# A change to a kernel

A Trainium2 kernel in raw Bass. Each change is traced through the code before it is run; then its result is given, and at the end why.

## The inputs

From the reference program:

~~~python
D_MODEL = 1024
BATCH = 1
SEQ = 256
DEPTH = 2
DEC_BATCH = 1
DEC_SEQ = 1024
PAST_LEN = 256
GRID_W = 64
N_HEADS = 16
HEAD_DIM = D_MODEL // N_HEADS
WIN_H = 8
WIN_W = 16
Q_BW = WIN_W
KEY_BW = 2 * WIN_W
CTX_QBLOCK = 128
D_FF = ((8 * D_MODEL // 3 + 255) // 256) * 256
N_BANDS = 16
PE_DIM = 1 + 2 * N_BANDS
FILT_W = 64
MOD_SHIFT = 0.05
DECAY_MIN = math.log(1e2) / 1.5
DECAY_MAX = math.log(1e2) / 0.3
N_HY = (DEPTH + 1) // 2
N_NA = DEPTH // 2
ALPHA = (2 * DEPTH) ** 0.25
BETA = (8 * DEPTH) ** -0.25
LN_EPS = 1e-5
kernel_name = "hyena_natten_deepnorm_dit_step"
_drawn_inputs = setup_inputs
def setup_inputs(seed: int = 0) -> dict:
    key = jax.random.key(seed)
    ks = iter(jax.random.split(key, 40))
    f32 = jnp.float32
    def nrm(shape, scale):
        return jax.random.normal(next(ks), shape, f32) * scale
    D = D_MODEL
    return {
        "x_prompt": nrm((BATCH, SEQ, D), 1.0),
        "x_sample": nrm((DEC_BATCH, DEC_SEQ, D), 1.0),
        "cache_k": nrm((DEC_BATCH, N_NA, N_HEADS, PAST_LEN, HEAD_DIM), 1.0),
        "cache_v": nrm((DEC_BATCH, N_NA, N_HEADS, PAST_LEN, HEAD_DIM), 1.0),
        "c": nrm((DEC_BATCH, D), 1.0),
        "c_ctx": nrm((D,), 1.0),
        "ada_w": nrm((DEPTH, D, 6 * D), 0.5 * D ** -0.5),
        "ada_b": nrm((DEPTH, 6 * D), 0.02),
        "ln1_g": 1.0 + nrm((DEPTH, D), 0.02),
        "ln1_b": nrm((DEPTH, D), 0.02),
        "ln2_g": 1.0 + nrm((DEPTH, D), 0.02),
        "ln2_b": nrm((DEPTH, D), 0.02),
        "ffn_w_in": nrm((DEPTH, D, 2 * D_FF), D ** -0.5),
        "ffn_w_out": nrm((DEPTH, D_FF, D), BETA * D_FF ** -0.5),
        "hy_w_in": nrm((N_HY, D, 3 * D), D ** -0.5),
        "hy_sconv_w": nrm((N_HY, 3, 3 * D), 3 ** -0.5),
        "hy_sconv_b": nrm((N_HY, 3 * D), 0.02),
        "hy_pe_w1": nrm((N_HY, PE_DIM, FILT_W), PE_DIM ** -0.5),
        "hy_pe_b1": nrm((N_HY, FILT_W), 0.02),
        "hy_pe_w2": nrm((N_HY, FILT_W, FILT_W), FILT_W ** -0.5),
        "hy_pe_b2": nrm((N_HY, FILT_W), 0.02),
        "hy_pe_w3": nrm((N_HY, FILT_W, 2 * D), FILT_W ** -0.5),
        "hy_sin_freq": 1.0 + nrm((N_HY, 2, FILT_W), 0.1),
        "hy_decay": jax.random.uniform(next(ks), (N_HY, 2 * D), f32, DECAY_MIN, DECAY_MAX),
        "hy_bias": nrm((N_HY, D), 1.0),
        "hy_w_out": nrm((N_HY, D, D), BETA * D ** -0.5),
        "na_w_qkv": nrm((N_NA, D, 3 * D), D ** -0.5),
        "na_rpb": nrm((N_NA, N_HEADS, 2 * WIN_H - 1, 2 * WIN_W - 1), 0.1),
        "na_w_out": nrm((N_NA, D, D), BETA * D ** -0.5),
    }
def setup_inputs(seed=0):
    import zlib
    import numpy as np
    out = dict(_drawn_inputs(seed))
    spreads = {}
    factors = {'cache_k': 8.0, 'cache_v': 7.547, 'na_rpb': 64.0}
    for name, (base, spread) in spreads.items():
        noise = np.random.default_rng([zlib.crc32(name.encode()), seed]).standard_normal(out[name].shape)
        drawn = base * np.exp(spread * noise) if base else spread * noise
        out[name] = __import__('jax').numpy.asarray(drawn.astype(out[name].dtype))
    for name, factor in factors.items():
        out[name] = (out[name] * factor).astype(out[name].dtype)
    return out
~~~

## The kernel

This version passes the check below. Parts that the changes do not touch are left out, as marked.

~~~python
import concourse.bass as bass
from concourse import mybir
from collections import namedtuple
from contextlib import ExitStack
import math
import numpy as np
F32 = mybir.dt.float32
F32R = mybir.dt.float32r
BF16 = mybir.dt.bfloat16
ALU = mybir.AluOpType
ACT = mybir.ActivationFunctionType
AX = mybir.AxisListType
D = 1024
KT = D // 128
LS, LP = 1024, 256
TOK = LS + LP
CHUNKS = ((0, 512), (512, 1024), (1024, TOK))
PARTS = ((0, LS), (LS, TOK))
DFF = 2816
FC = DFF // 256
# ... lines 21 to 34 left out
E_IN, E_FWD, E_INV, E_OUT, E_FFN, E_QKV = 24, 9, 16, 8, 6 * FC, 24
def hyena_natten_step(nc, t):
    ctx = ExitStack()
    with ctx:
        names = [0]
        def sb(name, shape, dt=F32, where=ctx):
            names[0] += 1
            return where.enter_context(nc.sbuf_tensor(f"{name}_{names[0]}", shape, dt))
        def sem(name, where=ctx):
            names[0] += 1
            if where is ctx:
                return ctx.enter_context(nc.semaphore(f"{name}_{names[0]}"))
# ... lines 47 to 65 left out
        mod = sb("mod", [128, 100, 2])
# ... lines 67 to 91 left out
        def at(c, i=None, n=0):
            return c if i is None or n == 0 else i * n + c
# ... lines 94 to 97 left out
        def split_hi(act, c, i=None, n=0, width=1024, used=None):
            s = c % 2
            act.wait_ge(w_loaded[s], at(16 * (c // 2) + 16, i, 8 * n))
            if used is not None:
# ... lines 102 to 105 left out
        def split_lo(pool, c, i=None, n=0, width=1024):
            s = c % 2
            pool.wait_ge(w_hi, at(c + 1, i, n))
            pool.tensor_tensor(wl[:, s, 0:width], raw[:, s, 0:width], wh[:, s, 0:width].bitcast(F32),
                               ALU.subtract).then_inc(w_split, 1)
# ... lines 111 to 122 left out
        def modulation(dve, done, layer, sc, sh, ln):
            m0 = layer * 48
            scale, shift = mod[:, m0 + sc * 8:m0 + sc * 8 + 8, :], mod[:, m0 + sh * 8:m0 + sh * 8 + 8, :]
            dve.tensor_scalar(aff[:, 0, :, :], scale, 1.0, None, ALU.add).then_inc(done, 1)
            dve.wait_ge(done, 1)
            if ln is None:
# ... lines 129 to 138 left out
        e0 = 0
        t_h, t_l = [x[:, :, :].rearrange("p k t -> p (k t)").rearrange("p (n d) -> p n d", n=10) for x in (a_h, a_l)]
        psum = ExitStack()
        banks = psum.enter_context(nc.psum_tensor("ps_front", [128, 4096], F32))
        with stage() as st:
# ... lines 144 to 214 left out
            def bank(s):
                return pg[0][:, s % 3 * 512:s % 3 * 512 + 512]
# ... lines 217 to 334 left out
            def _(pool):
# ... lines 336 to 380 left out
                split_lo(pool, ei)
                split_lo(pool, ei + 1)
                for k in range(0, KT, 2):
                    x_low(k)
                for i in range(4):
                    for j in range(5 if i == 3 else 6):
                        split_lo(pool, ei + 2 + j, i, 6)
            @block.scalar
            def _(act):
# ... lines 390 to 413 left out
                def odd_half(s):
# ... lines 415 to 417 left out
                    act.activation(odd[s % 2], bank(s)[:, 256:512], ACT.Copy).then_inc(odd_ok, 1)
# ... lines 419 to 513 left out
            def _(dve):
# ... lines 515 to 560 left out
                def combine(s):
# ... lines 562 to 565 left out
                    even = bank(s)[:, 0:256]
# ... lines 567 to 584 left out
                for s in range(40):
# ... lines 586 to 590 left out
                    if s == LAST_ROW + 1:
# ... lines 592 to 594 left out
                        dve.tensor_tensor(mod[:, 0:E_PE, :], pe_ad.rearrange("p (a b) -> p a b", b=2),
                                          adab[:, 0:E_PE].unsqueeze(2).to_broadcast([128, E_PE, 2]), ALU.add)
                        dve.tensor_tensor(mod[:, E_PE:16, :], acc_e[:, :, :],
# ... lines 598 to 622 left out
                for i in range(4):
                    for cc in range(2):
# ... lines 625 to 659 left out
                        if i == 3 and cc == 0:
                            dve.wait_ge(ad_ok, 48)
                            dve.tensor_tensor(mod[:, 16:40, :], acc_a[:, :, :],
                                              adab[:, 16:40].unsqueeze(2).to_broadcast([128, 24, 2]), ALU.add)
            @block.tensor
            def _(pe):
# ... lines 666 to 698 left out
                def transform(s):
# ... lines 700 to 709 left out
                    for side in range(2):
                        for k in range(ntaps):
                            blk = (side * ntaps + k) * 128
                            for term, (w, x) in enumerate(((wh_j, ph), (wh_j, pl), (wl_j, ph))):
                                last = pe.matmul(bank(s)[:, 256 * side:256 * side + 256], w[:, blk:blk + 128],
# ... lines 715 to 776 left out
        e0 = E_IN
        ef0, e0 = e0, e0 + E_FWD
        w0 = e0
        with stage() as st:
# ... lines 781 to 893 left out
            def _(pool):
# ... lines 895 to 899 left out
                split_lo(pool, ef0 + 1)
                for f in range(8):
                    if f < 7:
                        split_lo(pool, ef0 + 2 + f)
                    add(f, 0)
                    add(f, 1)
                split_lo(pool, e0, width=768)
                add(8, 0)
                split_lo(pool, e0 + 1, width=768)
# ... lines 909 to 912 left out
                for n in range(4, E_INV + 1):
                    pool.wait_ge(w_split, e0 + n)
                    split_lo(pool, e0 + n)
# ... lines 916 to 1121 left out
        NORM = namedtuple("NORM", "units ends prod acc sq s2_ok s1_ok stat cst sd rc dg bc xc xn hi xm_ok lo")
# ... lines 1123 to 1143 left out
        def qkv_parts(st, e0, place, pg, px, n2, y_out):
# ... lines 1145 to 1149 left out
            pv = [px[:, 0:512], px[:, 512:1024], pg[0][:, 0:512], pg[0][:, 512:1024]]
# ... lines 1151 to 1160 left out
            def qkv_sp_in(sp):
# ... lines 1162 to 1169 left out
                sp.wait_ge(n2.acc, 24)
# ... lines 1171 to 1236 left out
            def qkv_pool(pool):
# ... lines 1238 to 1244 left out
                split_lo(pool, e0 + 2)
                cache_lo(1)
                cache_lo(2)
                split_lo(pool, e0 + 3)
                cache_lo(3)
                with pool.Fori(0, 6) as i:
                    for j in range(2):
                        split_lo(pool, e0 + 4 + j, i, 2)
# ... lines 1253 to 1256 left out
                for j in range(2):
                    split_lo(pool, EV + 8 + j)
# ... lines 1259 to 1343 left out
            def qkv_first(pe, j, ci, ks=range(KT)):
                pe.wait_ge(w_split, e0 + j + 1)
                if j == 0:
                    pe.wait_ge(n2.acc, 23 + ci)
                else:
                    pe.wait_ge(n2.acc, 24)
# ... lines 1350 to 1384 left out
        def stage_rest(layer, e0):
# ... lines 1386 to 1388 left out
            with stage() as st:
# ... lines 1390 to 1394 left out
                xt = place("x_t", 0, [128, KT, TOK])
# ... lines 1396 to 1411 left out
                cv = place("st_var", 101440, [128, 8])
                cd = place("st_sd", 101472, [128, 8])
                cr = place("st_r", 101504, [128, 8])
                acc_a = place("ada_acc", 101536, [128, 10, 2])
                if last_layer:
                    pg = [st.enter_context(nc.psum_tensor(f"ps_r{layer}{g}", [128, 1536], F32)) for g in range(2)]
                    px = st.enter_context(nc.psum_tensor(f"ps_x{layer}", [128, 1024], F32))
                else:
                    pg, px = [banks[:, 1536 * g:1536 * g + 1536] for g in range(2)], banks[:, 3072:4096]
                an7, ya7, yb7, g7, h7, l7 = [sem(n, st) for n in ("an7", "ya7", "yb7", "g7", "h7", "l7")]
                x_in = [sem(f"x_in{k}", st) for k in range(KT)]
                xs_ok, coef1, coef2, xa_ok, y_out = [sem(n, st) for n in ("xs_ok", "coef1", "coef2", "xa_ok", "y_out")]
                silu, gated, hh_ok, hl_ok, out_mm, out_ok = [
                    sem(n, st) for n in ("silu", "gated", "hh_ok", "hl_ok", "out_mm", "out_ok")]
                hl_e, stat_e = sem("hl_e", st), sem("stat_e", st)
                cb_in, cb_ok, aw_in, ad_ok, aw_in2, ad_ok2, md_ok, md_r = [
                    sem(n, st) for n in ("cb_in", "cb_ok", "aw_in", "ad_ok", "aw_in2", "ad_ok2", "md_ok", "md_r")]
                aw_in = [aw_in, sem("aw_in1", st)]
                units1 = [(m, c) for m in range(6) for c in ORDER] + [(m, c) for c in ORDER for m in (6, 7)]
                units2 = [(m, c) for c in order2 for m in range(8)]
                ends1 = {(m, 1): e0 + m + 1 for m in range(8)}
                ends2 = {(3, order2[2]): eq - 2, (7, order2[2]): eq}
                n1, n2 = [NORM(u, e, *[sem(f"n{v}_{f}", st) for f in NORM._fields[2:]])
                          for v, (u, e) in enumerate(((units1, ends1), (units2, ends2)))]
                if not last_layer:
                    qkv_sp_in, qkv_sp, qkv_pool, qkv_act, qkv_dve, qkv_first, qkv_pe = qkv_parts(st, eq, place, pg, px, n2, y_out)
                block = st.enter_context(nc.Block())
                def chunk(ln, ci):
                    return (ORDER if ln is n1 else order2)[ci]
                def width(ln, ci):
                    c0, c1 = CHUNKS[chunk(ln, ci)]
                    return c1 - c0
                def adds(ln, n):
                    return sum(m >= 1 for m, c in ln.units[:n])
                def pos(ln, m, ci):
# ... lines 1447 to 1452 stand in the diff
                    for r in range(5):
                        for q in range(2):
                            step_in(1 + q, ef + 4 + 6 * q, r)
                            if products_too or r < 4 or q == 0:
                                step_out(q, ef + 8 + 6 * q, r)
                def end_slot(x, j):
                    return x[:, :, tail + 128 * j:tail + 128 * j + 128]
                def end_raw(c):
                    return raw[:, c % 2, :].rearrange("p (k d) -> p k d", d=128)
                @block.sync
                def _(sp):
                    src = t["x"] if layer == 0 else x_d
                    def load_x(k):
                        sp.dma_start(xt[:, k, :], src[k, :, :]).then_inc(x_in[k], 16)
                    def load_ada(n):
                        if n >= 2:
                            sp.wait_ge(ad_ok, 2 * n - 2)
                        sp.dma_start((aw, aw2)[n % 2][:, :], t["ada_t"][24 + n, :, :]).then_inc(aw_in[n % 2], 16)
                    for k in range(4):
                        load_x(k)
                    load_entry(sp, e0 + 2, wsrc(e0 + 2 - wsh))
                    for k in range(4, KT):
                        load_x(k)
                    if layer == 0:
                        sp.wait_ge(g7, 2)
                        sp.dma_start(cb0[:, :, :], t["crow"]).then_inc(cb_in, 16)
                        load_ada(0)
                        load_ada(1)
                    for m in range(7):
                        load_entry(sp, e0 + 3 + m, wsrc(e0 + 3 + m - wsh))
                        if layer == 0 and 1 <= m <= 3:
                            load_ada(2 * m)
                            load_ada(2 * m + 1)
                    def load_row(n, r):
                        sp.wait_ge(ad_ok2, at(2 * n + 1, r, 20))
                        sp.dma_start(aw[:, :], t["ada_t"][at(32 + n, r, 10), :, :]).then_inc(aw_in2, 16)
                    def step_in(i, e, r):
                        for j in range(4):
                            load_entry(sp, e + 2 + j, wsrc(at(e + 2 + j - wsh, r, 12)), r, 12)
                            if layer == 0 and r is None and j == 1:
# ... lines 1493 to 1496 left out
                            elif layer == 0 and r is not None:
# ... lines 1498 to 1512 left out
                    for ci in range(3):
                        c0, c1 = CHUNKS[order2[ci]]
                        for k in range(KT):
                            if last_layer:
                                sp.wait_ge(xa_ok, 8 + 8 * ci + k + 1)
                                sp.dma_start(t["y"][k, :, c0:c1], xt[:, k, c0:c1]).then_inc(y_out, 16)
                            else:
# ... lines 1520 to 1522 left out
                                sp.dma_start(x_d[k, :, c0:c1], xt[:, k, c0:c1]).then_inc(y_out, 16)
# ... lines 1524 to 1527 left out
                def _(pe):
                    def stat(ln, ci):
# ... lines 1530 to 1537 left out
                        small = pg[1] if last else px
# ... lines 1539 to 1547 left out
                    def means(ln, ci):
# ... lines 1549 to 1551 left out
                        pe.matmul(px[:, 0:c1 - c0], meanw[:, :], s1[:, c0:c1], start=True, stop=True).then_inc(ln.stat, 1)
                    def spread(ln, ci):
                        pe.wait_ge(ln.dg, ci + 1)
                        w = width(ln, ci)
                        d = (diag if ln is n1 else diag_e)[:, 0:w // 128, :]
                        pe.matmul(px[:, 512:512 + w].rearrange("p (a b) -> p a b", b=128), meanw[:, :], d,
                                  start=True, stop=True).then_inc(ln.bc, 1)
                    def out_unit(m, ci):
# ... lines 1560 to 1562 left out
                        if n >= 4:
                            pe.wait_ge(n1.acc, n - 3)
                        for k in range(KT):
# ... lines 1566 to 1571 left out
                            for term, (w, x) in enumerate(((wh, a_h), (wh, a_l), (wl, a_h))):
                                last = pe.matmul(bank(n, c1 - c0), w[:, (e0 + m) % 2, k * 128:k * 128 + 128], x[:, k, c0:c1],
# ... lines 1574 to 1589 left out
                    def step_in(i, e, r):
                        if r is None:
                            pe.wait_ge(n1.acc, 23)
                            first(0, 0)
                            pe.wait_ge(n1.acc, 24)
                            first(0, 1, range(3))
                            stat(n1, 2)
                            first(1, 0)
                            first(0, 1, range(3, 5))
                            means(n1, 2)
                            spread(n1, 2)
                            first(0, 1, range(5, 8))
                            first(1, 1)
                            first(0, 2)
                            first(1, 2)
                        for j in range(2 if r is None else 0, 4):
                            pe.wait_ge(w_split, at(e + j + 1, r, 12))
                            if j < 2:
                                pe.wait_ge((silu, gated)[j], at(2 * i, r, 4))
                                pe.wait_ge(out_ok, at(8 * (i - 1) + 7 + j, r, 16))
                            else:
                                pe.wait_ge((silu, gated)[j % 2], at(2 * i + 1, r, 4))
                            products(pe, e + j, [(k, a_h[:, k, :], a_l[:, k, :], pg[j % 2]) for k in range(KT)],
                                     CHUNKS).then_inc(w_used, 1)
                    def step_out(i, e, r):
                        pe.wait_ge(hl_ok, at(2 * i + 2, r, 4))
                        for m in range(8):
                            if m % 4 == 0:
                                pe.wait_ge(w_split, at(e + m // 4 + 1, r, 12))
                            if m < 2:
                                pe.wait_ge((silu, gated)[m], at(2 * i + 4, r, 4))
                            else:
                                pe.wait_ge(out_ok, at(8 + 8 * i + m - 1, r, 16))
                            last = products(pe, e + m // 4, [(2 * (m % 4) + k, hh[:, i % 2, k, :], hl[:, i % 2, k, :],
                                                              pg[m % 2]) for k in range(2)], CHUNKS)
                            last.then_inc(w_used if m % 4 == 3 else out_mm, 1)
                    rounds(step_in, step_out, False)
                    def end_pair(i, m, ci):
                        n = pos(n2, m, ci)
                        c0, c1 = CHUNKS[order2[ci]]
# ... lines 1630 to 1637 stand in the diff
                            pe.wait_ge(hl_e, 1)
                        if i == FC - 1 and ci == 1 and m == 0:
                            pe.wait_ge(hl_ok, 2 * FC)
                        for k in range(2):
                            blk = 2 * (m % 4) + k
                            if i < FC - 1:
                                w_h, w_l = [x[:, e % 2, blk * 128:blk * 128 + 128] for x in (wh, wl)]
# ... lines 1645 to 1651 stand in the diff
                            if ci == 2 and m % 4 == 3:
                                last.then_inc(w_used, 2)
                            else:
                                last.then_inc(n2.prod, 1)
                    pe.wait_ge(silu, 2 * FC)
                    pe.wait_ge(hl_ok, 2 * FC - 2)
# ... lines 1658 to 1666 stand in the diff
                            end_pair(FC - 1, m, ci)
                            if ci and m == 2:
                                stat(n2, ci - 1)
                            if ci and m == 4:
                                spread(n2, ci - 1)
                    if last_layer:
                        stat(n2, 2)
                        means(n2, 2)
                        spread(n2, 2)
                    else:
                        qkv_first(pe, 0, 0)
                        stat(n2, 2)
                        qkv_first(pe, 1, 0)
                        means(n2, 2)
                        qkv_first(pe, 0, 1, range(2))
                        spread(n2, 2)
                        qkv_first(pe, 0, 1, range(2, KT))
                        qkv_first(pe, 1, 1)
                        qkv_pe(pe)
                @block.scalar
                def _(act):
                    def square(ln, m, ci):
                        n = pos(ln, m, ci)
                        c0, c1 = CHUNKS[chunk(ln, ci)]
                        a = adds(ln, n)
                        act.wait_ge(ln.acc, n + 1)
                        if m and a >= 2:
                            act.wait_ge(ln.s2_ok, a - 1)
                        out = sq[:, a % 2, 0:c1 - c0] if m else s2[:, c0:c1]
                        act.activation(out, xt[:, m, c0:c1], ACT.Square).then_inc(ln.sq, 1)
                    def root(ln, ci):
                        w = width(ln, ci) // 64
                        act.wait_ge(ln.cst, 4 * ci + 4)
                        act.activation(cd[:, 0:w], cv[:, 0:w], ACT.Sqrt, bias=eps[:, :]).then_inc(ln.sd, 1)
                    def modulate(ln, ci, ks):
                        c0, c1 = CHUNKS[chunk(ln, ci)]
                        p = int(c0 >= LS)
                        for k in ks:
                            q = 8 * ci + k
                            act.wait_ge(ln.xn, q + 1)
                            act.activation(a_h[:, k, c0:c1], xt[:, k, c0:c1], ACT.Identity,
# ... lines 1708 to 1710 left out
                            act.activation((xm if ln is n1 else xm_e)[:, q % 2, 0:c1 - c0], xt[:, k, c0:c1], ACT.Identity,
                                           scale=aff[:, 0, k, p:p + 1], bias=aff[:, 1, k, p:p + 1]).then_inc(ln.xm_ok, 1)
                    def final(ci, ks):
                        c0, c1 = CHUNKS[order2[ci]]
                        for k in ks:
                            act.wait_ge(n2.xn, 8 * ci + k + 1)
                            act.activation(xt[:, k, c0:c1], xt[:, k, c0:c1], ACT.Identity, scale=ln_p[:, 4 * layer + 2, k:k + 1],
# ... lines 1718 to 1724 left out
                    for k in range(KT):
                        act.wait_ge(x_in[k], 16)
                        if layer == 0:
                            act.activation(xt[:, k, :], xt[:, k, :], ACT.Copy, scale=ALPHA).then_inc(xs_ok, 1)
                        else:
                            act.activation(xt[:, k, :], xt[:, k, :], ACT.Identity, scale=axs[:, 0, k:k + 1],
# ... lines 1731 to 1764 left out
                    def step_in(i, e, r):
                        for k in range(2):
                            act.wait_ge(w_used, at(e + 2 * k + 1, r, 12))
                            if not (r is None and k == 0):
# ... lines 1769 to 1780 left out
                            if r is None:
                                for n in range(4 * k, 4 * k + 4):
                                    act.activation(xt[:, n, :], xt[:, n, :], ACT.Identity, scale=axs[:, 0, n:n + 1],
# ... lines 1784 to 1802 left out
                            if ci and m == 2:
                                root(n2, ci - 1)
                            if ci == 1 and m == 3 and not last_layer:
                                act.wait_ge(coef2, 5)
                            if ci == 1 and m >= 4 or ci == 2 and m in (4, 5):
                                end_part(ci - 1, range(2 * m - 8, 2 * m - 6))
                    end_part(1, range(4, 6))
                    root(n2, 2)
                    end_part(1, range(6, 8))
                    end_part(2, range(8))
                    if not last_layer:
                        qkv_act(act)
                @block.gpsimd
                def _(pool):
                    def add_x(ln, m, ci):
                        n = pos(ln, m, ci)
                        c0, c1 = CHUNKS[chunk(ln, ci)]
                        a = adds(ln, n)
                        if m:
                            pool.wait_ge(ln.acc, n + 1)
                            if a:
                                pool.wait_ge(ln.s1_ok, a)
                            prev = xt[:, 0, c0:c1] if m == 1 else s1[:, c0:c1]
                            pool.tensor_tensor(s1[:, c0:c1], prev, xt[:, m, c0:c1], ALU.add).then_inc(ln.s1_ok, 1)
                    def low(ln, ci, ks):
                        c0, c1 = CHUNKS[chunk(ln, ci)]
                        for k in ks:
                            q = 8 * ci + k
                            pool.wait_ge(ln.hi, q + 1)
                            pool.wait_ge(ln.xm_ok, q + 1)
                            pool.tensor_tensor(a_l[:, k, c0:c1], (xm if ln is n1 else xm_e)[:, q % 2, 0:c1 - c0], a_h[:, k, c0:c1].bitcast(F32),
                                               ALU.subtract).then_inc(ln.lo, 1)
                    if layer == 0:
                        split_lo(pool, e0 + 1)
                    split_lo(pool, e0 + 2)
# ... lines 1838 to 1844 stand in the diff
                    add_x(n1, 6, 1)
                    low(n1, 0, range(3))
                    add_x(n1, 7, 1)
                    low(n1, 0, range(3, 8))
                    add_x(n1, 6, 2)
                    split_lo(pool, ef)
                    low(n1, 1, range(2))
                    add_x(n1, 7, 2)
                    low(n1, 1, range(2, 3))
                    split_lo(pool, ef + 1)
                    low(n1, 1, range(3, 8))
                    low(n1, 2, range(8))
                    def step_in(i, e, r):
                        for k in range(2):
                            split_lo(pool, e + 2 + 2 * k, r, 12)
                            if r == 4 and i == 2 and k == 1:
                                split_lo(pool, e + 3 + 2 * k, r, 12)
                                c0, c1 = CHUNKS[order2[0]]
                                pool.wait_ge(hh_ok, 2 * FC)
                                pool.tensor_tensor(hl[:, 0, k, c0:c1], sg[:, c0:c1], hh[:, 0, k, c0:c1].bitcast(F32),
                                                   ALU.subtract).then_inc(hl_e, 1)
                                pool.tensor_tensor(hl[:, 0, k, 0:LS], sg[:, 0:LS], hh[:, 0, k, 0:LS].bitcast(F32),
                                                   ALU.subtract).then_inc(hl_ok, 1)
                                pool.wait_ge(w_split, eq - 1)
                                pool.wait_ge(w_hi, eq)
                                pool.tensor_tensor(end_slot(a_l, 1), end_raw(eq - 1), end_slot(a_h, 1).bitcast(F32),
                                                   ALU.subtract).then_inc(w_split, 1)
                                continue
                            pool.wait_ge(hh_ok, at(2 * i + k + 1, r, 4))
                            pool.tensor_tensor(hl[:, i % 2, k, :], sg[:, :], hh[:, i % 2, k, :].bitcast(F32),
                                               ALU.subtract).then_inc(hl_ok, 1)
                            split_lo(pool, e + 3 + 2 * k, r, 12)
                    def step_out(i, e, r):
                        for j in range(2):
                            if not (r == 4 and i == 1):
                                split_lo(pool, e + 2 + j, r, 12)
                    rounds(step_in, step_out)
                    for ci in range(3):
                        for m in range(8):
                            add_x(n2, m, ci)
                            if not last_layer and (ci == 1 and m >= 4 or ci == 2 and m == 4):
                                low(n2, ci - 1, range(2 * m - 8, 2 * m - 6))
                            if not last_layer and ci == 2 and m == 3:
                                split_lo(pool, eq)
                    if not last_layer:
                        split_lo(pool, eq + 1)
                        low(n2, 1, range(2, 8))
                        low(n2, 2, range(8))
                        qkv_pool(pool)
                @block.vector
                def _(dve):
                    def accumulate(ln, m, ci):
                        n = pos(ln, m, ci)
                        c0, c1 = CHUNKS[chunk(ln, ci)]
                        p = int(c0 >= LS)
                        if ln.units[n] in ln.ends:
                            dve.wait_ge(w_used, ln.ends[ln.units[n]])
# ... lines 1902 to 1908 stand in the diff
                        c0, c1 = CHUNKS[chunk(ln, ci)]
                        a = adds(ln, n)
                        if m:
                            dve.wait_ge(ln.sq, n + 1)
                            if a:
                                dve.wait_ge(ln.s2_ok, a)
                            dve.tensor_tensor(s2[:, c0:c1], s2[:, c0:c1], sq[:, a % 2, 0:c1 - c0],
                                              ALU.add).then_inc(ln.s2_ok, 1)
                    def variance(ln, ci):
                        w = width(ln, ci) // 64
                        if ci == 2:
                            dve.wait_ge(stat_e, 1 + (ln is n2))
                        else:
                            dve.wait_ge(ln.stat, ci + 1)
                        small = pg[1] if ci == 2 else px
                        dve.tensor_copy(cm[:, 0:2 * w], small[:, 512:512 + 2 * w]).then_inc(ln.cst, 1)
                        dve.wait_ge(ln.cst, 4 * ci + 1)
                        dve.tensor_tensor(cv[:, 0:w], cm[:, 0:w], cm[:, 0:w], ALU.mult).then_inc(ln.cst, 1)
                        dve.wait_ge(ln.cst, 4 * ci + 2)
                        dve.tensor_tensor(cv[:, 0:w], cm[:, w:2 * w], cv[:, 0:w], ALU.subtract).then_inc(ln.cst, 1)
                        dve.wait_ge(ln.cst, 4 * ci + 3)
                        dve.tensor_scalar(cv[:, 0:w], cv[:, 0:w], 0.0, None, ALU.max).then_inc(ln.cst, 1)
                    def inverse(ln, ci):
                        w = width(ln, ci) // 64
                        tiles = w // 2
                        dve.wait_ge(ln.sd, ci + 1)
                        dve.reciprocal(cr[:, 0:w], cd[:, 0:w]).then_inc(ln.rc, 1)
                        dve.wait_ge(ln.rc, ci + 1)
                        if ci:
                            dve.wait_ge(ln.bc, ci)
                        dve.scalar_tensor_tensor((diag if ln is n1 else diag_e)[:, 0:tiles, :], ident[:, :].unsqueeze(1).to_broadcast([128, tiles, 128]),
                                                 float(D), cr[:, 0:w:2].unsqueeze(2).to_broadcast([128, tiles, 128]),
                                                 ALU.mult, ALU.mult).then_inc(ln.dg, 1)
                    def normalise(ln, ci, k0):
                        c0, c1 = CHUNKS[chunk(ln, ci)]
                        if k0 == 0:
                            dve.wait_ge(ln.stat, ci + 1)
                        for k in (k0, k0 + 1):
                            dve.tensor_tensor(xt[:, k, c0:c1], xt[:, k, c0:c1], px[:, 0:c1 - c0],
                                              ALU.subtract).then_inc(ln.xc, 1)
                        if k0 == 0:
                            dve.wait_ge(ln.bc, ci + 1)
                        for k in (k0, k0 + 1):
                            dve.wait_ge(ln.xc, 8 * ci + k + 1)
                            dve.tensor_tensor(xt[:, k, c0:c1], xt[:, k, c0:c1], px[:, 512:512 + c1 - c0],
                                              ALU.mult).then_inc(ln.xn, 1)
                    def ada_row(n, w, vec, done, r=None):
                        for q in range(2):
                            if n or q or r is not None:
                                dve.wait_ge(done, at(2 * n + q + (r is not None), r, 20))
                            dve.tensor_tensor_reduce(out=px[:, :], in0=w[:, :], in1=vec[:, q, :], scale=1.0, scalar=0.0,
                                                     op0=ALU.mult, op1=ALU.add,
                                                     accum_out=acc_a[:, n, q:q + 1]).then_inc(done, 1)
                    if layer == 0:
                        dve.wait_ge(an7, 1)
                        mirror(dve, end7[0], end7[1], ya7)
                        dve.wait_ge(ya7, 1)
                        skip_add(dve, end7[0], end7[2], 7, yb7)
                        dve.wait_ge(yb7, 1)
                        gate_mult(dve, end7[0], end7[0], end7[2], g7)
                        for h in range(2):
                            dve.wait_ge(h7, h + 1)
                            dve.tensor_tensor(a_l[:, 7, 512 * h:512 * h + 512], end7[0][h],
                                              a_h[:, 7, 512 * h:512 * h + 512].bitcast(F32), ALU.subtract).then_inc(l7, 1)
                        modulation(dve, coef1, layer, SC2, SH2, 4 * layer)
                    for m in range(6):
                        for ci in range(3):
                            if ci == 0:
                                dve.wait_ge(xs_ok, m + 1)
                            accumulate(n1, m, ci)
                            add_square(n1, m, ci)
                        if layer == 0 and 1 <= m <= 4:
                            for n in (2 * m - 2, 2 * m - 1):
                                if n == 0:
# ... lines 1983 to 1988 stand in the diff
                    if layer == 0:
                        dve.wait_ge(ad_ok, 16)
                        dve.tensor_tensor(mod[:, 40:48, :], acc_a[:, 0:8, :],
                                          adab[:, 40:48].unsqueeze(2).to_broadcast([128, 8, 2]), ALU.add).then_inc(md_ok, 1)
                    for m in (6, 7):
                        accumulate(n1, m, 0)
                        add_square(n1, m, 0)
                    variance(n1, 0)
                    inverse(n1, 0)
                    accumulate(n1, 6, 1)
                    add_square(n1, 6, 1)
                    normalise(n1, 0, 0)
                    normalise(n1, 0, 2)
                    normalise(n1, 0, 4)
                    accumulate(n1, 7, 1)
                    normalise(n1, 0, 6)
                    add_square(n1, 7, 1)
                    variance(n1, 1)
                    inverse(n1, 1)
                    accumulate(n1, 6, 2)
                    normalise(n1, 1, 0)
                    add_square(n1, 6, 2)
                    normalise(n1, 1, 2)
                    accumulate(n1, 7, 2)
                    normalise(n1, 1, 4)
                    add_square(n1, 7, 2)
                    normalise(n1, 1, 6)
                    variance(n1, 2)
                    inverse(n1, 2)
                    for k in range(0, KT, 2):
                        normalise(n1, 2, k)
                    dve.sem_inc(out_ok, 8)
                    dve.sem_inc(ad_ok2, 1)
                    def step_in(i, e, r):
                        for k in range(2):
                            if layer == 0 and r is not None:
# ... lines 2025 to 2030 left out
                                if i == 2 and k == 1:
                                    dve.wait_ge(ad_ok2, at(21, r, 20))
                                    tiles = bass.ds(at(48, r, 10), 10)
                                    dve.tensor_tensor(mod[:, tiles, :], acc_a[:, :, :],
# ... lines 2035 to 2044 left out
                    def step_out(i, e, r):
# ... lines 2046 to 2049 left out
                        for m in range(8):
# ... lines 2051 to 2054 left out
                            gate = mod[:, layer * 48 + G2 * 8 + m, :]
                            dve.wait_ge(out_ok, at(8 + 8 * i + m - 7, r, 16))
                            for p, (p0, p1) in enumerate(PARTS):
                                ins = dve.scalar_tensor_tensor(xt[:, m, p0:p1], pg[m % 2][:, p0:p1], gate[:, p:p + 1],
                                                               xt[:, m, p0:p1], ALU.mult, ALU.add)
# ... lines 2060 to 2064 left out
                    dve.wait_ge(out_ok, 8 * (FC - 1))
# ... lines 2066 to 2089 left out
        with stage() as st:
# ... lines 2091 to 2120 left out
            def local(u):
                return unit(u)[1] is not None
# ... lines 2123 to 2136 left out
                s = 6 * (u // 2 % 2) + 3 * (u % 2)
                return x[:, s:s + 5:2, :]
            def p_ctx(x, g):
                s = 14 + 4 * (g % 2)
                return x[:, s:s + 4, :]
            def width(u):
                return 640 if local(u) else 256
            def views(a, i, g):
                hh, j, _ = unit(2 * g)
                rows = slice(64 * hh, 64 * hh + 64)
                if j is None:
                    return a[rows, i, LS:TOK], ps_o[rows, 0:256]
                return grid(a[rows, i, 0:LS], 0, 16, 16 * j, 16), ps_o[rows, 0:256].rearrange("p (r c) -> p r c", c=16)
            def run(eng, prologue, step):
                prologue()
                step(0, 0, False)
                for i in range(7):
                    for g in range(1, G + 1):
                        step(i, g, False)
                for g in range(1, G + 1):
                    step(7, g, True)
            def scored(g, last):
                return not (last and g >= G - 1)
            @block.sync
            def _(sp):
                def load_v(pair, n):
                    if n < 4:
                        v = v_d[0:LS, pair, :, :].rearrange("(b r c) s d -> r c b (s d)", r=4, c=GW)
                        for r in range(4):
                            sp.dma_start(vt[32 * r:32 * r + 32, 4 * n:4 * n + 4, :, :].rearrange("p b s d -> p b (s d)").bitcast(F32),
                                         v[r, BANDS[n]:BANDS[n] + 32, :, :]).then_inc(v_in[n], 16)
                    elif n == 4:
                        sp.dma_start(vt[:, 16 + 4 * (pair % 2):18 + 4 * (pair % 2), :, :].bitcast(F32), vc_d[pair, :, :, :, :]).then_inc(v_in[4 + pair % 2], 16)
                    else:
                        sp.dma_start(vt[:, 18 + 4 * (pair % 2):20 + 4 * (pair % 2), :, :].rearrange("p b s d -> p b (s d)").bitcast(F32),
# ... lines 2172 to 2180 stand in the diff
                    load_v(i, 4)
                    load_v(i, 5)
                    sp.wait_ge(s_mm, unit_at(i, 10 - U))
                    load_qk(sp, qq[0], kk[0], i, 0, kq_in[0], kq_in[0])
                    sp.wait_ge(bm_ok, local_at(i, 8 - 16))
                    load_bias(sp, bias, i, 0, b_in[0])
                    for n in range(3):
                        sp.wait_ge(pv_mm, group_at(i, PV0 + 6 + n - G))
                        load_v(i, n)
                        if n == 0:
                            sp.wait_ge(bm_ok, local_at(i, 16 - 16))
                            load_bias(sp, bias, i, 1, b_in[1])
                    sp.wait_ge(s_mm, unit_at(i, 20 - U))
                    load_qk(sp, qq[1], kk[1], i, 1, kq_in[1], kq_in[1])
                    sp.wait_ge(pv_mm, group_at(i, PV0 + 9 - G))
                    load_v(i, 3)
            @block.tensor
            def _(pe):
                def scores(i, u):
                    hh, j, half = unit(u)
                    first = i * 96 + 96 * (u // U) + 96 * hh
                    if u % 10 == 0 and first:
                        pe.wait_ge(kq_in[hh], first)
                    if u >= 2:
                        pe.wait_ge(sm_ok, unit_at(i, u - 1))
                    out = ps_s[u % 2]
                    c0 = LS + 128 * half if j is None else 256 * j + 128 * half
                    if j is None:
                        parts = ((out[:, 0:256], kk[hh][:, LS:TOK]),)
                    else:
                        k = kk[hh][:, 0:LS]
                        parts = ((out[:, 0:256], kk[hh][:, TOK:1536]),
                                 (out[:, 256:512].rearrange("p (r c) -> p r c", c=32), grid(k, 4 * half, 8, BANDS[j], 32)),
                                 (out[:, 512:640].rearrange("p (r c) -> p r c", c=32), grid(k, 4 * half + 8, 4, BANDS[j], 32)))
                    for dst, keys in parts:
# ... lines 2216 to 2235 left out
                def mix(i, g):
# ... lines 2237 to 2239 left out
                    if hh == 0:
                        if j is None:
# ... lines 2242 to 2244 left out
                    if j is not None:
# ... lines 2246 to 2249 left out
                    v0 = (16 if j is not None else 18) + 4 * (i % 2)
                    uses = [(v0, c, 0, 256)]
                    if j is not None:
# ... lines 2253 to 2423 left out
def host_layout(inputs):
# ... lines 2425 to 2440 left out
    ln = np.stack([g[n][l] for l in range(2) for n in ("ln1_g", "ln1_b", "ln2_g", "ln2_b")]).reshape(8, 8, 128)
# ... lines 2442 to 2502 left out
    def ffn(l):
        inn = tiles(g["ffn_w_in"][l]).reshape(2, FC, 2, 128, 1024).transpose(1, 2, 0, 3, 4).reshape(FC, 4, 128, 1024)
        o = g["ffn_w_out"][l].reshape(FC, 2, 128, 2, 4, 128).transpose(0, 3, 2, 4, 1, 5).reshape(FC, 2, 128, 1024)
        seq = [inn[0]]
        for i in range(1, FC):
            seq += [inn[i], o[i - 1]]
        return np.concatenate(seq + [o[FC - 1]])
# ... lines 2510 to 2547 left out
~~~

## The check

Each version is built for the chip and then run in the instruction-level simulator with its race detector on. The run must end, and the outputs must be finite and agree with the reference within bounds. A version can fail by a data race, a semaphore race, a deadlock, NaN or inf, wrong values, a read of memory that it has not written, or a refusal by the build. The simulator fills memory that was never written with NaN and refuses most reads of bytes that still belong to an earlier tile.

## Change 1, to the kernel above

~~~diff
--- before.py
+++ after.py
@@ -1447,6 +1447,12 @@
                     return ln.units.index((m, chunk(ln, ci)))
                 def bank(n, w):
                     return pg[n % 4 // 3][:, n % 4 % 3 * 512:n % 4 % 3 * 512 + w]
+                def place_of(ln, n, w):
+                    if ln is n1:
+                        return bank(n, w)
+                    if n in (4, 5):
+                        return px[:, 512 * (n - 4):512 * (n - 4) + w]
+                    return bank(n if n < 4 else n - 6, w)
                 sq = pg[1][:, 512:1536].rearrange("p (n c) -> p n c", c=512)
                 def rounds(step_in, step_out, products_too=True):
                     step_in(0, ef, None)
@@ -1630,8 +1636,8 @@
                         e, j = (eq - 4 if i < FC - 1 else eq - 2) + m // 4, m // 4
                         if i < FC - 1 and n == 3:
                             pe.wait_ge(gated, 2 * FC)
-                        if i < FC - 1 and n >= 4:
-                            pe.wait_ge(n2.acc, n - 3)
+                        if i < FC - 1 and n >= 6:
+                            pe.wait_ge(n2.acc, n - 5 if n < 10 else n - 3)
                         if ci == 0 and m % 4 == 0:
                             pe.wait_ge(w_split, e + 1)
                         if i == FC - 1 and n == 0:
@@ -1645,7 +1651,7 @@
                             else:
                                 w_h, w_l = [end_slot(x, j)[:, blk, :] for x in (a_h, a_l)]
                             for term, (w, x) in enumerate(((w_h, hh), (w_h, hl), (w_l, hh))):
-                                last = pe.matmul(bank(n, c1 - c0), w, x[:, i % 2, k, c0:c1],
+                                last = pe.matmul(place_of(n2, n, c1 - c0), w, x[:, i % 2, k, c0:c1],
                                                  start=i == FC - 2 and k == 0 and term == 0,
                                                  stop=i == FC - 1 and k == 1 and term == 2)
                         if i == FC - 1:
@@ -1658,9 +1664,9 @@
                     pe.wait_ge(out_ok, 8 * (FC - 1))
                     for ci in range(3):
                         for m in range(8):
-                            if ci == 0 and m < 4:
+                            if ci == 0 and m < 6:
                                 if m == 0:
-                                    for n in range(4):
+                                    for n in range(6):
                                         end_pair(FC - 2, n, 0)
                             else:
                                 end_pair(FC - 2, m, ci)
@@ -1838,7 +1844,7 @@
                     for m in range(6):
                         for ci in range(3):
                             add_x(n1, m, ci)
-                        if m < 5:
+                        if m < 4:
                             split_lo(pool, e0 + 3 + m)
                     add_x(n1, 6, 0)
                     add_x(n1, 7, 0)
@@ -1902,7 +1908,7 @@
                         else:
                             dve.wait_ge(ln.prod, sum(u not in ln.ends for u in ln.units[:n + 1]))
                         tile = layer * 48 + (G1 if ln is n1 else G2) * 8 + m
-                        dve.scalar_tensor_tensor(xt[:, m, c0:c1], bank(n, c1 - c0), mod[:, tile, p:p + 1],
+                        dve.scalar_tensor_tensor(xt[:, m, c0:c1], place_of(ln, n, c1 - c0), mod[:, tile, p:p + 1],
                                                  xt[:, m, c0:c1], ALU.mult, ALU.add).then_inc(ln.acc, 1)
                     def add_square(ln, m, ci):
                         n = pos(ln, m, ci)
@@ -1983,6 +1989,7 @@
                                     dve.wait_ge(cb_ok, 1)
                                 dve.wait_ge(aw_in[n % 2], 16 * (n // 2) + 16)
                                 ada_row(n, (aw, aw2)[n % 2], cb0, ad_ok)
+                    split_lo(dve, e0 + 7)
                     dve.wait_ge(xs_ok, KT)
                     if layer == 1:
                         modulation(dve, coef1, layer, SC2, SH2, 4 * layer)
@@ -2172,9 +2179,11 @@
                                      v_d[LS:TOK, pair, :, :].rearrange("(b k) s d -> k b (s d)", k=128)).then_inc(v_in[6 + pair % 2], 16)
                 for j in range(2):
                     sp.wait_ge(v_out[j], 16 * 5)
-                for n in (0, 4, 1, 2, 3, 5):
+                for n in (0, 4, 1):
                     load_v(0, n)
                 load_qk(sp, qq[1], kk[1], 0, 1, kq_in[1], kq_in[1])
+                for n in (2, 3, 5):
+                    load_v(0, n)
                 for i in range(1, 8):
                     if i >= 2:
                         sp.wait_ge(pv_mm, group_at(i, PV0 - G))
~~~

### Trace

1. The diff, hunk by hunk.
   - New `place_of(ln, n, w)`: for `n1` it is `bank`; for `n2`, units 4 and 5 go to px banks 0 and 1, and later units go to `bank(n - 6)`.
   - PE `end_pair`: the reuse wait starts at n = 6, with thresholds `n - 5` below 10 and `n - 3` after.
   - PE matmul destination becomes `place_of`.
   - PE preloop runs six FC-2 products instead of four.
   - Pool: `if m < 5` becomes `if m < 4`, which drops one `split_lo` (semaphores `w_hi`, `w_split`, buffers raw, wh, wl).
   - DVE `accumulate` reads `place_of`.
   - DVE gains `split_lo(dve, e0 + 7)` after the six-m loop.
   - Sync, attention stage: the `qq[1]`/`kk[1]` load moves ahead of v pieces 2, 3 and 5.

2. Bank map for n2. n = 0..3 use banks 0..3 (pg[0] three banks, then pg[1][:, 0:512]). n = 4, 5 use px[:, 0:512] and px[:, 512:1024]. n = 6..9 use banks 0..3 again; n = 10 uses bank 0; n = 23 uses 17 % 4 = 1. Writer and reader call the same function, so they agree. Waits: n = 6 overwrites unit 0 and waits acc 1; n = 9 overwrites unit 3 and waits acc 4; n = 10 overwrites unit 6 and waits acc 7; n = 23 overwrites unit 19 and waits acc 20. Each threshold is exact. Widths are at most 512 fp32, one bank.

3. Is px still busy when units 4 and 5 open their groups? In layer 0 `ada_row` writes `out=px[:, :]` during the rounds. `out_ok` reaches 80 after `step_out(0, ..)` at r = 4, which precedes DVE's `step_in(2, ..)` with more ada rows, so that wait alone is not enough. At n == 3 PE executes `pe.wait_ge(gated, 2 * FC)`, that is 22, the last gate of the same step. DVE waits `ad_ok2` 21 inside k == 1 of that step. The gate instruction itself is in left-out lines after it; in the printed order the ada work stands ahead. Nothing printed contradicts that order. For layer 1 px was last read by `normalise(n1, 2, ..)`, before `dve.sem_inc(out_ok, 8)`.

4. Do the statistics overwrite px while unit 4 or 5 waits? `stat(n2, 0)` is issued at ci = 1, m = 2, after `end_pair(FC - 2, 2, 1)`, n = 10, which waited acc 7. Units 4 and 5 are read by acc 6. FC-2 for n = 4 starts with `start`, FC-1 adds later, and no matmul with `start` touches its px bank between, so the bits the Trainium skill describes under PSUM (a first matmul clears the whole bank's bits) are not disturbed. Closed.

5. Preloop dependencies. Unit 4 with ci == 0 waits `w_split` e + 1 with e = eq - 3, so eq - 2. Pool's step at r = 4, i = 2, k = 1 does `split_lo(e + 5)` = entry eq - 3 before it waits `hh_ok` for hl_e. The slot's prior user, entry eq - 5, is consumed by PE in step_in. No cycle.

6. End of n2 against QKV. Units 22 and 23 now sit in banks 0 and 1. `qkv_first(pe, 0, 0)` waits `n2.acc` 23 and `(0, 1)` waits 24. If chunk 0 lands in pg[0][:, 0:512] and chunk 1 in the next bank, both match. Destination lines are left out; the thresholds fit banks 0 and 1 exactly.

7. The moved split. Pool ran, after m = 0..4, splits e0+3..e0+7. After the change m = 0..3 gives e0+3..e0+6, and e0+7 belongs to DVE. `split_lo` waits only `wait_ge(w_hi, c + 1)` and ends with `.then_inc(w_split, 1)`. `w_split` is a running count: PE takes count c + 1 to mean entry c is ready. All increments must therefore arrive in entry order.

8. Is DVE's increment ordered before pool's next, entry ef = e0 + 8? Pool first does `add_x(n1, 6, 0)`, waiting `n1.acc` 19. DVE issues accumulate for that unit after its split. The Trainium skill on PSUM calls the VectorE queue strict FIFO, and the later increment is on the same engine stream. This side closes.

9. Is pool's increment for entry e0 + 6 ordered before DVE's for e0 + 7? Pool reaches `split_lo(pool, e0 + 6)` after add_x for m = 3, following acc 12. DVE reaches its split after 18 accumulates (m = 0..5).
   - DVE's m loop waits on `prod` or `w_used`, `sq`, `xs_ok`, `aw_in`, and its own `s2_ok` and `ad_ok`. No pool semaphore appears.
   - PE's m = 5 needs entry e0 + 5 split, count e0 + 6, not e0 + 7.
   - `w_hi` e0 + 8 comes from ACT, whose slot parity is 1; reuse concerns entry e0 + 5. Its squares wait on `s2_ok`, a DVE signal.
   - The raw load of e0 + 7 reuses the slot of e0 + 5, so it concerns count e0 + 6. Loads of ada rows wait on `ad_ok`, from DVE. The bodies of `load_entry` and of `split_hi`'s optional wait are left out.
   So no printed edge puts the pool's split of e0 + 6 first.

10. Consequence. With count e0 + 6, either the pool's split of e0 + 6 or the DVE's split of e0 + 7 can raise it to e0 + 7. A PE wait for e0 + 7 (unit m = 6) can be met by DVE's increment while wl slot 0 is unfinished. Elsewhere a handover is guarded: `pool.wait_ge(w_split, e0 + n)` stands before `split_lo(pool, e0 + n)`, and `pool.wait_ge(w_split, eq - 1)` before the last end split. The added DVE call has no such guard. Timing may usually favour pool, as it splits two m trips earlier, but a happens-before check does not depend on timing.

11. Operand legality of the DVE split: fp32 SBUF subtraction writing wl through the same helper; both SBUF inputs start at partition 0. Slot 1 of wl was last read by PE for e0 + 5, and the unit m = 5 has been accumulated by then. No separate data fault.

12. Attention hunk. v piece n has its own semaphore for n = 0, 1, 2, 3, and pieces 4 and 5 use `v_in[4]` and `v_in[6]`. The load into `qq[1]` signals `kq_in[1]`, also its own. The `v_out` waits still precede all of them. Only issue order changes.

13. Forecast: the PSUM rearrangement holds on the printed lines. The unguarded increment of `w_split` from DVE, unordered with the pool's increment for e0 + 6, is met first, in layer 0 already, and should be reported as a semaphore race.

Verdict before the run: it fails with a semaphore race (chance of passing: 13 in 100).

### Result

The version failed with a semaphore race.

~~~text
SemaphoreRace: DVE (I-15812) increments semaphore 103:w_split_17 from 56 to 57 and is not ordered after SP (I-7117)'s wait for it >= 56, which can be met by Pool (I-15188) (incremented it to 56) and also by this update: on hardware the wait may pass after either.
~~~

## Trying a fix

Steps 9 and 10 found this handover. With `e0` 49, Pool's 55 to 56 is entry 55 and DVE's 56 to 57 entry 56; the wait that either can satisfy is SP's for 56. DVE needs a wait for `e0 + 7` before its split; layer 1 shares the line.

~~~diff
--- before.py
+++ after.py
@@ -1990,4 +1990,5 @@
                                 dve.wait_ge(aw_in[n % 2], 16 * (n // 2) + 16)
                                 ada_row(n, (aw, aw2)[n % 2], cb0, ad_ok)
+                    dve.wait_ge(w_split, e0 + 7)
                     split_lo(dve, e0 + 7)
                     dve.wait_ge(xs_ok, KT)
~~~

The wait orders DVE's 56 to 57 after Pool's 55 to 56, so it follows every increment that SP's wait counts. Pool's next split comes after `n1.acc` 19, which follows DVE's split. A deadlock is unlikely: Pool's split of `e0 + 6` needs only `n1.acc` up to 12 and an earlier `w_hi`. The remaining risk is a hidden fault in the px placement or the QKV banks, whose destination lines are left out. Chance of passing: 83 in 100.

The patched version passed the check.

The patched version passed, so the wait cures the fault: DVE's increment now follows those that SP's wait counts. The run does not show a chip's result, as the patched version was not run on one. The patch keeps every hunk of the change. It gives up only the freedom of DVE's split, and of the DVE work queued behind it, to run before Pool's split of `e0 + 6`. No hunk was tested alone.

## Why change 1 failed

The deciding rule concerns a wait for at least a count: an increment that the wait did not count is safe when it is ordered after the wait, or after the increments that the wait counted. DVE's increment was ordered after neither. Before the change Pool made both increments in program order, which supplied the second order.

SP's wait is likely the one before the load of entry 57, which reuses raw slot 57 % 2 = 1, the slot of entry 55; the body of `load_entry` is left out. If that wait does guard that load, a chip could compute wrong values: if DVE increments first, SP may overwrite raw slot 1 while Pool still reads entry 55 (not run).

The trace in hindsight. The forecast was right; steps 7, 9 and 10 decided it. Step 10 offered a PE wait for `e0 + 7`, while the message names SP's wait for the same count.

False details: step 3, "DVE waits `ad_ok2` 21": `at(21, r, 20)` at r = 4 is 101. Step 9, "slot parity is 1": entry e0 + 7 = 56 has parity 0. Step 10, "wl slot 0 is unfinished": entry 55 uses slot 1. Step 11, "Slot 1 of wl": entries 54 and 56 use slot 0. Step 9's list of DVE waits also leaves out `cb_ok`, whose producer is not printed.

Steps 3, 6 and 9 rested partly on left-out lines. The patched version keeps the px placement and passed, which settles the doubts of steps 3 and 6 for the check; the message settles that of step 9.

To carry over. When one increment of a running-count semaphore moves to another engine, check every wait that does not count it, DMA issuers included: the moved increment must be ordered after that wait, or after the increments that the wait counts. Later increments, such as Pool's for `ef` here, need the same check against the waits that count the moved one.
